# A change to a kernel

A Trainium2 kernel in raw Bass. Each change is traced through the code before it is run; then its result is given, and at the end why.

## The inputs

From the reference program:

~~~python
D_MODEL = 1024
BATCH = 1
SEQ = 128
DEPTH = 1
DEC_BATCH = 1
DEC_SEQ = 512
PAST_LEN = 128
GRID_W = 64
NA_HEADS = 8
NA_HEAD_DIM = 64
NA_WIDTH = NA_HEADS * NA_HEAD_DIM
NA_KH = 8
NA_KW = 16
NA_QB = 16
NA_KB = NA_QB + NA_KW
NA_SCALE = NA_HEAD_DIM ** -0.5
Q_BLOCK = 128
M_HEADS = 4
M_DK = 128
M_DV = 128
M_WIDTH = M_HEADS * M_DV
M_CHUNK = 128
M_SCALE = M_DK ** -0.5
M_F_BIAS_LO = 3.0
M_F_BIAS_HI = 6.0
CONV_WIDTH = 512
CONV_K = 3
D_FF = ((8 * D_MODEL // 3 + 255) // 256) * 256
N_BRANCH = 3
N_MOD = 6
EPS = 1e-6
NEG = -1e30
SPLITS = ([NA_WIDTH] * 3
          + [M_HEADS * M_DK, M_HEADS * M_DK, M_WIDTH, M_WIDTH, 2 * M_HEADS, 2 * M_HEADS]
          + [CONV_WIDTH] * 3
          + [N_BRANCH * D_MODEL])
D_IN = sum(SPLITS)
SPLIT_IDX = np.cumsum(SPLITS)[:-1].tolist()
kernel_name = 'hybrid_na_mlstm_conv_diffusion_step'
~~~

The reference program's inputs, by name, type and shape:

~~~text
x_prompt: float32 [1, 128, 1024]
x_sample: float32 [1, 512, 1024]
c: float32 [1, 1024]
cache_k: float32 [1, 1, 8, 128, 64]
cache_v: float32 [1, 1, 8, 128, 64]
state_C: float32 [1, 1, 2, 4, 128, 128]
state_n: float32 [1, 1, 2, 4, 128]
state_m: float32 [1, 1, 2, 4]
c_ctx: float32 [1024]
w_ada: float32 [1, 1024, 6144]
b_ada: float32 [1, 6144]
g_pre_mix: float32 [1, 1024]
g_post_mix: float32 [1, 1024]
g_pre_ffn: float32 [1, 1024]
g_post_ffn: float32 [1, 1024]
w_in: float32 [1, 1024, 8208]
b_gate: float32 [1, 3072]
m_b_i: float32 [1, 2, 4]
m_b_f: float32 [1, 2, 4]
na_rpb: float32 [1, 8, 15, 31]
m_norm_g: float32 [1, 512]
conv_w: float32 [1, 3, 512]
w_br_na: float32 [1, 512, 1024]
w_br_m: float32 [1, 512, 1024]
w_br_cv: float32 [1, 512, 1024]
w_out: float32 [1, 1024, 1024]
w_ffn_gate: float32 [1, 1024, 2816]
w_ffn_up: float32 [1, 1024, 2816]
w_ffn_down: float32 [1, 2816, 1024]
~~~

## The kernel

This version passes the check below. Parts that the changes do not touch are left out, as marked.

~~~python
import concourse.bass as bass
from concourse import mybir
from contextlib import ExitStack
F32 = mybir.dt.float32
F32R = mybir.dt.float32r
ALU = mybir.AluOpType
ACT = mybir.ActivationFunctionType
X = mybir.AxisListType.X
P = 128
D = 1024
KD = D // P
CTX, LAT = 128, 512
T = LAT + CTX
HT = T // 2
TT = T // P
EPS = 1e-6
HEADS, DH = 8, 64
GRID, ROWS = 64, LAT // 64
QB, KB, KW = 16, 32, 16
NQB = GRID // QB
# ... lines 21 to 25 left out
CH = LAT // P
RW = 36
FF = 2816
FK = FF // P
UW = 256
BIG = 1e30
ROOM = 212832
NA_SCALE = DH ** -0.5
M_SCALE = DK ** -0.5
C_NAQ, C_NAK, C_NAV, C_MQ, C_MK, C_MV, C_MO, C_MIF = 0, 512, 1024, 1536, 2048, 2560, 3072, 3584
C_CB, C_CC, C_CX, C_GATE = 3600, 4112, 4624, 5136
R_BADA, R_GPM, R_GPF, R_BG, R_MG, R_CW, R_C = 0, 48, 56, 64, 88, 92, 104
NROWS = 120
DOWN_TILES = [2] + [4] * ((FK - 2) // 4)
# ... lines 40 to 48 stand in the diff
        for p in range(2):
            u.append((kind, p, KD, UW))
# ... lines 51 to 67 stand in the diff
                u.append(("out", (c, h, r), 4, 512))
# ... lines 69 to 75 left out
UNITS = weight_units()
BLOCKS_HELD = 4
def parts_of(n):
    kind, _, kc, w = UNITS[n]
    return 1 if kind == "mif" else kc * w // 1024
BLOCKS = [(n, p) for n in range(len(UNITS)) for p in range(parts_of(n))]
# ... lines 82 to 88 stand in the diff
    return KD, P
UNIT_OF = {(k, w): n for n, (k, w, _, _) in enumerate(UNITS)}
NA_UNITS = ([("lat", hp, j) for hp in (0, 1) for j in range(NQB)] + [("ctx", 0, 0)]
            + [("lat", hp, j) for hp in (2, 3) for j in range(NQB)] + [("ctx", 1, 0)])
ML_UNITS = []
# ... lines 94 to 96 left out
for st in range(CH):
    for dr in range(2):
# ... lines 99 to 106 stand in the diff
        g = len(groups)
        groups.append(dict(kind=kind, unit=unit, what=what, eng=drain_engine(kind, what),
                           bank=g % 4 if bank is None else bank))
        plan.append(("group", g))
        return g
    def tiles(n):
        kind = UNITS[n][0]
# ... lines 114 to 117 left out
    def use(n, *parts):
        split_to(BLOCK_OF[n, parts[0]] + BLOCKS_HELD)
        for p in parts:
            plan.append(("use", BLOCK_OF[n, p]))
    def split_to(end):
        while ahead[0] < min(end, len(BLOCKS)):
            if UNITS[BLOCKS[ahead[0]][0]][0] == "mif":
                plan.append(("zero", ahead[0]))
            plan.append(("split", ahead[0]))
# ... lines 127 to 135 stand in the diff
            if UNITS[n][:2] == ("cc", 0) and j == 0:
                plan.append(("mstat",))
            if UNITS[n][:2] == ("cx", 0) and j == 0:
                plan.append(("mexp",))
            if UNITS[n][:2] == ("cx", 0) and j == 3:
# ... lines 141 to 146 stand in the diff
            x = groups[-1]
            if x["kind"] == "cx" and x["what"][1] == 1:
                held.append(("conv", UNITS[n][1], x["what"][0]))
            kind, turn = x["kind"], {"v": ("vt", 3), "mv": ("mvt", 2)}.get(x["kind"])
# ... lines 151 to 191 stand in the diff
                for s in range(N + 2):
# ... lines 193 to 200 left out
        if kind == "mo" and which == 1:
# ... lines 202 to 209 stand in the diff
                               (10, 11, 12, 13, 14))):
# ... lines 211 to 231 left out
        group(k, UNIT_OF[(k, i)], f, h, bank=(4 if k == "fu" else 0) + 2 * h + f)
# ... lines 233 to 277 left out
PLAN, GROUPS, _rounds = make_plan()
# ... lines 279 to 284 left out
def drains(eng, g):
    return sum(1 for x in GROUPS[:g + 1] if x["eng"] == eng)
def last_user(bank, g):
    prev = [i for i in range(g) if GROUPS[i]["bank"] == bank]
    return prev[-1] if prev else None
# ... lines 290 to 296 stand in the diff
    kind, which = UNITS[n][:2]
# ... lines 298 to 300 left out
def lo_engine(b):
    return "V" if BLOCKS[b][0] <= UNIT_OF[("mif", 0)] else "P"
# ... lines 303 to 311 stand in the diff
    LAST[(_x["kind"], UNITS[_x["unit"]][1] if _x["kind"] not in ("kout",) else 0, _x["what"])] = _g
def gid(kind, which, *what):
    return LAST[(kind, which, what)]
def program(nc, a, out):
    ctx = ExitStack()
    with ctx:
        base = (nc.sbuf_base + 31) // 32 * 32
        ctx.enter_context(nc.sbuf_tensor("whole", [P, ROOM // 4], F32))
        def at(name, shape, offset, dt=F32):
            size = 4
            for n in shape[1:]:
                size *= n
            assert offset + size <= ROOM, name
            return nc.alloc_sbuf_tensor_at(name, shape, dt, offset=base + offset)
        def chain(start, *items):
            got = []
            for name, shape, dt in items:
                got.append(at(name, shape, start, dt))
                size = 4
                for n in shape[1:]:
                    size *= n
                start += (size + 31) // 32 * 32
            return got, start
        (raw, w_hi, w_lo, h_hi, h_lo), R0 = chain(
# ... lines 336 to 350 stand in the diff
            ("braw", [P, 2, 512], F32), ("sx", [P, 2, 2, NKEY], F32), ("pt", [P, 2, 2, NKEY], F32))
        MQ = ROOM - 10240 * 3 - 10336
        assert _e <= MQ, _e
        (mq, mk, mv, att), _ = chain(
            MQ, ("mq", [P, MH, T], F32), ("mk", [P, MH, T], F32), ("mv", [P, TT, MH, 129], F32),
            ("att", [P, 4, T], F32))
        xt = at("xt", [P, TT, D], R1)
        xnt = at("xnt", [P, KD, T], R1 + 20480)
# ... lines 359 to 364 stand in the diff
            ("mcols", [P, TT, 4, 8], F32), ("dec", [P, 8, CH], F32), ("e_sb", [P, 2, 2, P], F32),
# ... lines 366 to 368 left out
        MG = _e - 5120 - 20480
# ... lines 370 to 373 left out
        st = [at(f"stat{i}", [RW, T], R1 + 2560 * i) for i in range(7)]
# ... lines 375 to 383 stand in the diff
        h32 = at("h32", [P, 2, KD, P], _e)
        (ff, sg, y2, yb, yb_junk), _e = chain(
            R1 + 20480 + 8192, ("ff", [P, FK, T], F32), ("sg", [P, 4, HT], F32),
            ("y2", [P, TT, 512], F32), ("yb", [P, 2, 512], F32), ("yb_junk", [P, 512], F32))
# ... lines 388 to 393 stand in the diff
            return [sem(n) for n in names.split()]
        const_in, rows_in, kc_in, gb_in = sems("const_in rows_in kc_in gb_in")
# ... lines 396 to 411 stand in the diff
        f_neg, f_exp, f_ln, s_exp_in, s_exp, nat_rd, ms_tr, ms_rd, m_fin = sems(
            "f_neg f_exp f_ln s_exp_in s_exp nat_rd ms_tr ms_rd m_fin")
        ml_a, ml_dm, ml_e, ml_kw, ml_st, ml_b, ml_tmp, ml_c, ml_h = sems(
            "ml_a ml_dm ml_e ml_kw ml_st ml_b ml_tmp ml_c ml_h")
        conv_rd, bo_hid, bo_lod, merged_add = sems("conv_rd bo_hid bo_lod merged_add")
        mo_rd, hm_sq, hm_rstd, hm_nrm, hm_tr, hm_out = sems("mo_rd hm_sq hm_rstd hm_nrm hm_tr hm_out")
# ... lines 418 to 420 left out
        stored, c_out = sem("stored"), sems("c_out0 c_out1")
        block = ctx.enter_context(nc.Block())
        def half(h):
            return slice(h * HT, (h + 1) * HT)
        def tok(t):
            return slice(t * P, (t + 1) * P)
        def wait_release(eng, b, rnd=0):
            kind, value = RELEASE[b]
            eng.wait_ge(gemm_done if kind == "gemm" else part_done, value + GROUPS_A_ROUND * rnd)
        def wait_lo(eng, b, rnd=0):
# ... lines 431 to 437 left out
        def split_low(ve, eng, b, rnd=0):
# ... lines 439 to 448 left out
        def weight(buf, n, k, f=0):
# ... lines 450 to 456 stand in the diff
        def source(b, rnd=0):
            n, part = BLOCKS[b]
# ... lines 459 to 467 stand in the diff
            elif kind == "down":
                m, k0, c0 = "w_ffn_down", DOWN_FIRST[which[1]] + 2 * part, which[0] * 512
# ... lines 470 to 476 left out
            else:
                m = "w_in"
# ... lines 479 to 486 stand in the diff
                    src = bass.AP(a["rpb"].tensor, (2 * hp + i) * 1024 + (7 - r) * 64, [[1, QB], [1, 512]])
                    eng.dma_start(braw[QB * r:QB * (r + 1), i, :], src).then_inc(landed, 16)
        @block.sync
        def _(sp):
            sp.dma_start(cst[:, :], a["consts"]).then_inc(const_in, 16)
            sp.dma_start(rows[:, :], a["rows"]).then_inc(rows_in, 16)
            def load(b, rnd=0):
                if b >= BLOCKS_HELD:
                    wait_lo(sp, b - BLOCKS_HELD, rnd)
                mif = UNITS[BLOCKS[b][0]][0] == "mif"
                dst = raw_mif(b).rearrange("p (k w) -> p k w", k=KD) if mif else block_of(raw, b)
                sp.dma_start(dst, source(b, rnd)).then_inc(raw_in[b % BLOCKS_HELD], 16)
            def load_x(t):
                if t >= 2:
# ... lines 501 to 511 stand in the diff
                         a["cache_k"][0, 0].rearrange("h p d -> p h d")).then_inc(kc_in, 16)
            for step in PROGRAM:
# ... lines 514 to 521 left out
                elif step[0] == "na_end":
# ... lines 523 to 527 left out
                    sp.dma_start(out["v"][0, 0].rearrange("h s d -> s h d"),
# ... lines 529 to 534 stand in the diff
                    sp.wait_ge(ml_c, n + 1)
                    sp.dma_start(out["C"][0, 0, dr, 2 * hp:2 * hp + 2].rearrange("h d e -> d h e"),
                                 cout[:, n % 2, :, 0:128]).then_inc(c_out[n % 2], 16)
# ... lines 538 to 557 left out
        def _(pool):
            seen = [0]
            def link(ins):
                seen[0] += 1
                ins.then_inc(pool_order, 1)
                pool.wait_ge(pool_order, seen[0])
# ... lines 564 to 572 stand in the diff
                rstd(small[:, 8 + t:9 + t], small[:, t:t + 1], 1, D).then_inc(x_rstd, 1)
# ... lines 574 to 590 left out
            for step in PROGRAM:
# ... lines 592 to 596 left out
# ... lines 597 to 615 stand in the diff
# ... lines 616 to 628 left out
                elif step[0] == "mstat":
                    pool.wait_ge(stored, 32)
                    pool.wait_ge(na_out, len(NA_UNITS))
                    pool.dma_start(cl[:, :, 0:128],
# ... lines 633 to 645 stand in the diff
                    pool.wait_ge(act_drain, drains("A", step[1]))
# ... lines 647 to 671 left out
        def _(act):
            seen = [0]
            def link(ins):
                seen[0] += 1
                ins.then_inc(act_order, 1)
                act.wait_ge(act_order, seen[0])
# ... lines 678 to 683 stand in the diff
# ... lines 684 to 712 left out
            def drain(g, rnd=0):
# ... lines 714 to 781 left out
                elif kind == "mo":
                    f, h = x["what"]
# ... lines 784 to 792 stand in the diff
                    if which:
                        act.wait_ge(dve_drain, drains("V", gid("fu", which - 1, f, h)) + DRAINS_A_ROUND * rnd)
                    nc.scalar.activation(sg[:, 2 * f + h, :], bank, ACT.Silu).then_inc(act_drain, 1)
                elif kind in ("out", "down"):
# ... lines 797 to 804 left out
# ... lines 805 to 812 stand in the diff
# ... lines 813 to 832 left out
                elif step[0] == "use":
# ... lines 834 to 836 left out
                    if UNITS[n][:2] == ("gate", (1, 0)) and part == 0:
# ... lines 838 to 846 stand in the diff
# ... lines 847 to 923 left out
        def _(dve):
            seen = [0]
            def link(ins):
                seen[0] += 1
                ins.then_inc(dve_order, 1)
                dve.wait_ge(dve_order, seen[0])
# ... lines 930 to 941 left out
            def drain(g, rnd=0):
# ... lines 943 to 998 left out
                elif kind == "br":
# ... lines 1000 to 1005 left out
                    dve.wait_ge(dve_drain, drains("V", g))
                    if b == 2:
# ... lines 1008 to 1039 stand in the diff
                    tile = ff[:, 2 * which + f, half(h)] if isinstance(rnd, int) else \
                        ff[:, :, :].rearrange("p k t -> p (k t)")[:, bass.ds((2 * which + f) * T + h * HT
                                                                             + rnd * (2 * T), HT)]
                    nc.vector.tensor_tensor(tile, bank, sg[:, 2 * f + h, :], ALU.mult).then_inc(dve_drain, 1)
            dve.wait_ge(cols_tr, 1)
# ... lines 1045 to 1053 stand in the diff
                    with dve.Fori(0, FF_ROUNDS) as rnd:
# ... lines 1055 to 1081 left out
                elif step[0] == "use":
# ... lines 1083 to 1085 left out
                    if UNITS[n][:2] == ("gate", (1, 0)) and part == 0:
# ... lines 1087 to 1092 stand in the diff
                        nc.vector.tensor_tensor(h_lo[:, k, :], xnt[:, k, :], h_hi[:, k, :].bitcast(F32),
                                                ALU.subtract).then_inc(h_lod, 1)
# ... lines 1095 to 1339 left out
        def _(pe):
            def bank_free(g, rnd=0):
                prev = last_user(GROUPS[g]["bank"], g)
                if prev is not None:
                    e = GROUPS[prev]["eng"]
                    pe.wait_ge(act_drain if e == "A" else dve_drain, drains(e, prev) + DRAINS_A_ROUND * rnd)
            def three(dst, wh, wl, xh, xl, first, last):
                nc.tensor.matmul(dst, wh, xh, start=first, stop=False)
                nc.tensor.matmul(dst, wh, xl, start=False, stop=False)
                return nc.tensor.matmul(dst, wl, xh, start=False, stop=last)
# ... lines 1350 to 1352 left out
            def group(g, rnd=0):
                x = GROUPS[g]
                kind, n, what = x["kind"], x["unit"], x["what"]
                which = UNITS[n][1]
# ... lines 1357 to 1380 stand in the diff
                        ins = nc.tensor.transpose(full[:, i * P:(i + 1) * P], vg[:, 4 * c + i, :], ident)
# ... lines 1382 to 1392 left out
                else:
# ... lines 1394 to 1396 left out
                    for k in range(UNITS[n][2]):
                        if kind == "br":
                            xh, xl = bo_hi, bo_lo
# ... lines 1400 to 1407 stand in the diff
            def part(kind, c, t, i):
# ... lines 1409 to 1429 left out
                return ins
# ... lines 1431 to 1437 stand in the diff
                        for s in FF_BODY:
# ... lines 1439 to 1454 left out
                elif step[0] == "kc":
                    pe.wait_ge(kc_in, 16)
                    pe.wait_ge(xt_act, 4)
# ... lines 1458 to 1467 stand in the diff
                    _, sub, s = step
# ... lines 1469 to 1577 left out
                elif step[0] == "hm" and step[1] == 2:
# ... lines 1579 to 1585 left out
# ... lines 1586 to 1591 stand in the diff
                    for hh in range(2):
# ... lines 1593 to 1598 left out
# ... lines 1599 to 1605 stand in the diff
    c[:, 256:384] = np.where(s < t, BIG, 0)
    for y, j in enumerate((0, 1, 3)):
        q = j * QB + QB - 1 - np.arange(P)[:, None] % QB
# ... lines 1609 to 1617 stand in the diff
# ... lines 1618 to 1643 left out
~~~

## The check

Each version is built for the chip and then run in the instruction-level simulator with its race detector on. The run must end, and the outputs must be finite and agree with the reference within bounds. A version can fail by a data race, a semaphore race, a deadlock, NaN or inf, wrong values, a read of memory that it has not written, or a refusal by the build. The simulator fills memory that was never written with NaN and refuses most reads of bytes that still belong to an earlier tile. The race detector takes semaphore waits and drains, with what follows from them, as order. Queue order serves between TensorE's matmuls and transposes, except in the row-tile case below; on another engine it does not order a compute instruction's write after an earlier compute instruction's read, whatever the distance. It also counts as data races, when nothing orders them, two engines on one PSUM bank and 32-partition quadrant, reads included; two matmuls from different row tiles of one tiling mode into one bank and quadrant; and two Pool instructions in which different Q7 cores both read or both write the same 16 partitions, the cores being counted from each operand's start partition. A wait on an engine's compute instruction covers its earlier compute instructions. Most reads of SBUF or PSUM bytes last written under another tensor's name are refused, padding included.

## Change 1, to the kernel above

~~~diff
--- before.py
+++ after.py
@@ -40,9 +40,6 @@
 DOWN_FIRST = [sum(DOWN_TILES[:i]) for i in range(len(DOWN_TILES))]
 def weight_units():
     u = []
-    ada = lambda which, i: ("ada", (which, i), KD, UW)
-    for i in range(4):
-        u += [ada(1, i), ada(0, i)]
     for p in range(2):
         u += [("q", p, KD, UW), ("k", p, KD, UW), ("v", p, KD, UW)]
     for kind in ("mq", "mk", "mv"):
@@ -51,17 +48,12 @@
     u.append(("mif", 0, KD, P))
     for p in range(2):
         u += [("cc", p, KD, UW), ("cx", p, KD, UW), ("cb", p, KD, UW)]
-    late = {2: [[(4, i)] for i in range(4)], 0: [[(3, i)] for i in range(4)],
-            1: [[(2, i), (5, i)] for i in range(4)]}
     for b in (2, 0, 1):
         if b == 0:
             u += [("mo", 0, KD, UW), ("mo", 1, KD, UW)]
         for i in range(4):
             u.append(("gate", (b, i), KD, UW))
-            extra = [ada(*x) for x in late[b][i]]
-            u += extra[:1]
             u.append(("br", (b, i), 4, UW))
-            u += extra[1:]
     for r in range(2):
         for c in range(2):
             for h in range(2):
@@ -82,7 +74,7 @@
 BLOCK_OF = {np_: b for b, np_ in enumerate(BLOCKS)}
 def block_shape(b):
     kind, _, kc, w = UNITS[BLOCKS[b][0]]
-    if kind in ("ada", "br"):
+    if kind == "br":
         return 4, UW
     if kind in ("out", "down"):
         return 2, 512
@@ -99,8 +91,24 @@
         for hp in range(2):
             ML_UNITS.append((st if dr == 0 else CH - 1 - st, dr, hp, st == 0, st == CH - 1))
 def drain_engine(kind, what):
-    return "V" if kind in ("cx", "cb", "br", "mif", "vt", "mvt", "ada_col", "fu", "kout", "out", "down") else "A"
+    return "V" if kind in ("cx", "cb", "br", "mif", "vt", "mvt", "fu", "kout", "out", "down") else "A"
 FIRST_DOWN = ([0, 1], [2, 3, 4])
+ADA = (1, 0, 4, 3, 2, 5)
+def late_ada():
+    late = [[("ada_load", 8), ("ada_load", 9)], []]
+    for idx in range(2, len(ADA)):
+        for kp in range(KD // 2):
+            u = 4 * idx + kp
+            last = kp == KD // 2 - 1
+            late.append([("ada", idx, kp)] + [("ada_row", idx)] * last)
+            late.append([("ada_load", u + 2)] if u + 2 < 24 else [])
+            if last and ADA[idx] in (4, 3):
+                late.append([("ada_fold", idx)])
+            elif last:
+                late += [[("ada_wide", idx, q)] for q in range(4)]
+            else:
+                late.append([])
+    return late
 def make_plan():
     plan, groups = [], []
     def group(kind, unit, *what, bank=None):
@@ -127,9 +135,13 @@
             ahead[0] += 1
     held = []
     side = []
+    late = late_ada()
     def unit(n):
+        if n == 0:
+            use(0, 0, 1)
+            plan.append(("unit0",))
         for j, emit in enumerate(tiles(n)):
-            if j % 2 == 0 and j // 2 < parts_of(n):
+            if n and j % 2 == 0 and j // 2 < parts_of(n):
                 use(n, j // 2)
             if UNITS[n][:2] == ("br", (1, 3)) and j == 0:
                 plan.append(("out_split", 0, 6))
@@ -141,6 +153,8 @@
                 plan.append(("mcols",))
             if side:
                 plan.extend(side.pop(0))
+            if late and UNITS[n][0] in ("gate", "br") and UNITS[n][1] >= (0, 1) and UNITS[n][1][0] < 2:
+                plan.extend(late.pop(0))
             if held:
                 plan.append(held.pop())
             emit()
@@ -151,41 +165,32 @@
             if turn and x["what"] in ((1, 0), (1, 1)):
                 for c in range(turn[1]):
                     group(turn[0], n, x["what"][1], c)
+    plan.append(("xnorm",))
+    for k in range(KD):
+        plan.append(("xturn", k))
+    for kp in range(KD // 2):
+        plan.append(("ada", 0, kp))
+    plan.append(("ada_row", 0))
+    plan.append(("ada", 1, 0))
+    plan.append(("ada_fold", 0))
+    for kp in range(1, KD // 2):
+        plan.append(("ada", 1, kp))
     split_to(2)
-    plan.append(("xnorm",))
-    for n in range(8):
-        use(n, 0, 1)
-        group("ada_row", n)
-        if n < 4:
-            plan.extend([("xturn", 2 * n), ("xturn", 2 * n + 1)])
-        if n:
-            group("ada_col", n - 1)
-        if n in (2, 4, 6):
-            plan.append(("h", n // 2 - 1))
-        if n in (3, 5, 7):
-            plan.append(("hsplit", n // 2 - 1))
-    group("ada_col", 7)
-    plan += [("h", 3), ("hsplit", 3)]
+    plan += [("ada_row", 1), ("ada_fold", 1)]
+    for i in range(KD // 2):
+        plan += [("h", i), ("hsplit", i)]
     plan.append(("kc",))
     plan.append(("bias0",))
-    n = 8
-    pending = []
+    n = 0
     while UNITS[n][0] != "out":
         kind, which = UNITS[n][0], UNITS[n][1]
-        if kind == "ada":
-            use(n, 0, 1)
-            group("ada_row", n)
-            pending.append(n)
-        else:
-            if kind == "mif":
-                for s in side:
-                    plan.extend(s)
-                side = []
-                group("kout", n)
-                plan.append(("na_end",))
-            unit(n)
-            while pending:
-                group("ada_col", pending.pop(0))
+        if kind == "mif":
+            for s in side:
+                plan.extend(s)
+            side.clear()
+            group("kout", n)
+            plan.append(("na_end",))
+        unit(n)
         if kind == "v":
             if which == 0:
                 N = len(NA_UNITS)
@@ -202,8 +207,7 @@
             for c in range(TT + 2):
                 side.append([("hm", 1, c)] * (c < TT) + [("hm", 2, c - 2)] * (c >= 2))
         n += 1
-    while pending:
-        group("ada_col", pending.pop(0))
+    assert not late
     plan += [("out_split", 6, 8), ("out_start",)]
     slots = {}
     for t, times in enumerate(((0, 1, 2, 3, 5), (2, 3, 4, 5, 7), (4, 5, 6, 7, 9), (9, 10, 10, 11, 12),
@@ -290,7 +294,7 @@
 def release_of(b):
     n, p = BLOCKS[b]
     by_column = block_shape(b) == (KD, P)
-    mine = [g for g, x in enumerate(GROUPS) if x["unit"] == n and x["kind"] not in ("ada_col", "vt", "mvt", "kout")
+    mine = [g for g, x in enumerate(GROUPS) if x["unit"] == n and x["kind"] not in ("vt", "mvt", "kout")
             and (not by_column or x["what"][0] == p)]
     if mine:
         return "gemm", max(mine) + 1
@@ -303,9 +307,6 @@
 def lo_ready(b):
     e = lo_engine(b)
     return e, sum(1 for i in range(b + 1) if lo_engine(i) == e)
-ADA = [n for n, u in enumerate(UNITS) if u[0] == "ada"]
-def ada_slot(n):
-    return ADA.index(n) % 2
 RELEASE = [release_of(b) for b in range(len(BLOCKS))]
 LAST = {}
 for _g, _x in enumerate(GROUPS):
@@ -336,15 +337,14 @@
             0, ("raw", [P, BLOCKS_HELD, 1024], F32), ("w_hi", [P, BLOCKS_HELD, 1024], F32R),
             ("w_lo", [P, BLOCKS_HELD, 1024], F32R),
             ("h_hi", [P, KD, T], F32R), ("h_lo", [P, KD, T], F32R))
-        (cst, cols, mod, half_bg, cond, sil, small, adarow, gbias, neghalf), R1 = chain(
-            R0, ("cst", [P, 736], F32), ("cols", [P, NROWS], F32), ("mod", [P, 4, KD, 2], F32),
-            ("half_bg", [P, 24], F32), ("cond", [P, KD, 4], F32R), ("sil", [P, 16], F32),
-            ("small", [P, 64], F32), ("adarow", [4, 2, UW], F32), ("gbias", [RW, 3], F32),
+        (cst, cols, mod, half_bg, cond, small, adarow, gbias, neghalf), R1 = chain(
+            R0, ("cst", [P, 488], F32), ("cols", [P, NROWS], F32), ("mod", [P, 4, KD, 2], F32),
+            ("half_bg", [P, 24], F32), ("cond", [P, KD, 32], F32), ("small", [P, 64], F32), ("adarow", [P, 512], F32), ("gbias", [RW, 3], F32),
             ("neghalf", [P, 8], F32))
         ident = cst[:, 0:128]
         mask_m = cst[:, 128:384].rearrange("p (d t) -> p d t", d=2)
         mask_na = cst[:, 384:480].rearrange("p (y k) -> p y k", y=3)
-        sel = cst[0:4, 480:736].rearrange("p (c m) -> p c m", c=2)
+        sel = cst[:, 480:484]
         (naq, nak, vtok, kct, vg, bm, braw, sx, pt), _e = chain(
             R1, ("naq", [P, 4, T], F32), ("nak", [P, 4, T], F32), ("vtok", [P, 10, 512], F32),
             ("kct", [P, 4, CTX], F32), ("vg", [P, 9, P], F32), ("bm", [P, 3, 2, NKEY], F32),
@@ -359,6 +359,8 @@
         rows = at("rows", [NROWS, P], R1 + 61440)
         kcr = at("kcr", [P, 512], R1 + 62464)
         junk = at("junk", [P, D], MQ)
+        ada1 = at("ada1", [P, KD, D], 16384)
+        ada0 = at("ada0", [P, KD, D], ROOM - 32768)
         (bo_hi, bo_lo, cl, cout, hsum, mnat, mcols, dec, e_sb, st_sb, kw_sb, tmp_sb, num_sb, merged, gt), _e = chain(
             R1, ("bo_hi", [P, 4, T], F32R), ("bo_lo", [P, 4, T], F32R), ("cl", [P, 8, 129], F32),
             ("cout", [P, 2, 2, 129], F32), ("hsum", [P, TT, 512], F32), ("mnat", [RW, T], F32),
@@ -375,9 +377,9 @@
         mo = at("mo", [P, MH, T], MQ)
         hmt = at("hmt", [P, MH, T], MQ + 10240)
         g1 = at("g1", [P, 2, D], MQ + 20480)
-        bb1 = at("bb1", [P, 2, D], MQ + 20480 + 10336)
+        adaw = [at(f"adaw{i}", [P, 2, D], o) for i, o in enumerate((MQ + 20480 + 10336, R1 + 20480 + 8192))]
+        bb = at("bb", [P, 2, 2, 512], MG - 8256)
         g2 = at("g2", [P, 2, D], R1 + 20480)
-        bb2 = at("bb2", [P, 2, D], R1 + 20480 + 8192)
         x1 = at("x1", [P, TT, D], R1)
         (xb, xn, junk2), _e = chain(
             R1 + 20480 + 8192 + 27648, ("xb", [P, 2, D], F32), ("xn", [P, 2, D], F32), ("junk2", [P, D], F32))
@@ -388,6 +390,10 @@
         assert _e <= ROOM
         ps = ctx.enter_context(nc.psum_tensor("ps", [P, 8, 512], F32))
         A = [ps[:, 4 + i, :] for i in range(4)]
+        def ada_bank(idx):
+            return idx if idx < 2 else 7
+        def fold_of(idx):
+            return ps[:, 2 + idx, 0:16] if idx < 2 else ps[:, 6, 16 * idx:16 * idx + 16]
         def sem(name):
             return ctx.enter_context(nc.semaphore(name))
         def sems(names):
@@ -396,16 +402,18 @@
         x_in = [sem(f"x_in{t}") for t in range(TT)]
         raw_in = [sem(f"raw_in{i}") for i in range(BLOCKS_HELD)]
         vc_in, br0_in, br_in, state_in = sems("vc_in br0_in br_in state_in")
-        bc1_in, bc2_in = sems("bc1_in bc2_in")
+        bb_in, bb_zero = sems("bb_in bb_zero")
+        ada_in = [sem(f"ada_in{i}") for i in range(4)]
+        ada_mm, ada_rd, ada_sum, ada_fd, ada_wd, ada_wrd = sems("ada_mm ada_rd ada_sum ada_fd ada_wd ada_wrd")
         xb_in = sems("xb_in0 xb_in1")
         hi_done, lo_by = sem("hi_done"), dict(V=sem("lo_by_vector"), P=sem("lo_by_pool"))
         mif_zero = sem("mif_zero")
         gemm_done, part_done, act_drain, dve_drain = sems("gemm_done part_done act_drain dve_drain")
         act_order, dve_order, pool_order = sems("act_order dve_order pool_order")
-        cols_tr, cols_rd, cond_hi, cond_rd, kc_tr, kc_rd = sems("cols_tr cols_rd cond_hi cond_rd kc_tr kc_rd")
+        cols_tr, cols_rd, cond_zero, cond_rd, kc_tr, kc_rd = sems("cols_tr cols_rd cond_zero cond_rd kc_tr kc_rd")
         x_sq, x_rstd, x_nrm, xl_tr, xc_tr = sems("x_sq x_rstd x_nrm xl_tr xc_tr")
         xt_dve, xt_act, xc_dve = sems("xt_dve xt_act xc_dve")
-        mod_in, h_aff, h_hid, h_lod = sems("mod_in h_aff h_hid h_lod")
+        mod_in, h_aff, h_aff_pool, h_hid, h_lod = sems("mod_in h_aff h_aff_pool h_hid h_lod")
         bias_rd, bias_zero, mv_ones = sems("bias_rd bias_zero mv_ones")
         na_sc, na_add, na_max, na_exp, na_prob, na_tr, na_pt, na_pv, na_out = sems(
             "na_sc na_add na_max na_exp na_prob na_tr na_pt na_pv na_out")
@@ -450,7 +458,7 @@
             kind = UNITS[n][0]
             if kind == "br":
                 return block_of(buf, BLOCK_OF[n, 0])[:, k, f * P:(f + 1) * P]
-            if kind in ("ada", "out", "down"):
+            if kind in ("out", "down"):
                 per = block_shape(BLOCK_OF[n, 0])[0]
                 return block_of(buf, BLOCK_OF[n, k // per])[:, k % per, :]
             return block_of(buf, BLOCK_OF[n, f])[:, k, :]
@@ -459,9 +467,7 @@
             kind, which = UNITS[n][:2]
             kc, w = block_shape(b)
             k0, c0 = 0, 0
-            if kind == "ada":
-                m, k0, c0 = "w_ada", 4 * part, which[0] * D + which[1] * UW
-            elif kind == "br":
+            if kind == "br":
                 m, c0 = ("w_br_na", "w_br_m", "w_br_cv")[which[0]], which[1] * UW
             elif kind == "out":
                 m, k0, c0 = "w_out", 4 * which[1] + 2 * part, which[0] * 512
@@ -479,8 +485,13 @@
                 c0 = dict(q=C_NAQ, k=C_NAK, v=C_NAV, mq=C_MQ, mk=C_MK, mv=C_MV, mo=C_MO, cc=C_CC, cx=C_CX,
                           cb=C_CB)[kind] + which * UW + part * P
             return a[m][0, k0 * P:(k0 + kc) * P, c0:c0 + w].rearrange("(k p) w -> p k w", p=P)
-        def row_to_all(name, c0):
-            return bass.AP(a[name].tensor, c0, [[0, P], [1, D]])
+        def ada_source(m, k):
+            return a["w_ada"][0, k * P:(k + 1) * P, m * D:(m + 1) * D]
+        def ada_tile(u):
+            idx, kp = divmod(u, KD // 2)
+            if idx < 2:
+                return (ada1, ada0)[idx][:, 2 * kp:2 * kp + 2, :]
+            return adaw[u % 2]
         def load_bias(eng, landed, hp):
             for i in range(2):
                 for r in range(ROWS):
@@ -501,11 +512,18 @@
                     sp.wait_ge(x1_rd, t - 1)
                 src = a["x_sample"][0, tok(t), :] if t < CH else a["x_prompt"][0]
                 sp.dma_start(xb[:, t % 2, :], src).then_inc(xb_in[t % 2], 16)
-            load(0)
-            load(1)
+            def load_ada(u):
+                idx, kp = divmod(u, KD // 2)
+                for i in range(2):
+                    sp.dma_start(ada_tile(u)[:, i, :], ada_source(ADA[idx], 2 * kp + i)).then_inc(ada_in[u % 4], 16)
             for t in range(TT):
                 src = a["x_sample"][0, tok(t), :] if t < CH else a["x_prompt"][0]
                 sp.dma_start(xt[:, t, :], src).then_inc(x_in[t], 16)
+            for u in range(7):
+                load_ada(u)
+            load(0)
+            load(1)
+            load_ada(7)
             load(2)
             load(3)
             sp.dma_start(kcr[:, :].rearrange("p (h d) -> p h d", h=HEADS),
@@ -529,6 +547,15 @@
                                  vtok[:, 8, :].rearrange("p (h d) -> p h d", h=HEADS)).then_inc(stored, 16)
                 elif step[0] == "kc":
                     load_bias(sp, br0_in, 0)
+                elif step[0] == "ada_load":
+                    u = step[1]
+                    if u == 8:
+                        sp.wait_ge(bo_lod, 8)
+                    elif u == 9:
+                        sp.wait_ge(hm_tr, TT)
+                    else:
+                        sp.wait_ge(ada_mm, u - 1)
+                    load_ada(u)
                 elif step[0] == "ml" and step[1] == 1 and ML_UNITS[step[2]][0] == CH:
                     n = step[2]
                     _, dr, hp, _, _ = ML_UNITS[n]
@@ -564,9 +591,9 @@
             def rstd(dst, src, width, n):
                 link(nc.gpsimd.tensor_scalar(dst, src, 1.0 / n, EPS, ALU.mult, ALU.add))
                 return nc.gpsimd.tensor_tensor(dst, dst, neghalf[:, 0:width], ALU.pow)
+            nc.gpsimd.memset(cond[:, :, :], 0.0).then_inc(cond_zero, 1)
             link(nc.gpsimd.memset(neghalf[:, :], -0.5))
             nc.gpsimd.memset(bm[:, :, :, 256:NKEY], 0.0).then_inc(bias_zero, 1)
-            nc.gpsimd.memset(mv[:, :, :, 128:129], 1.0).then_inc(mv_ones, 1)
             pool.dma_start(gbias[:, :], a["gbias"]).then_inc(gb_in, 16)
             for t in range(TT):
                 pool.wait_ge(x_sq, t + 1)
@@ -597,19 +624,17 @@
                 elif step[0] == "split" and lo_engine(step[1]) == "P":
                     split_low(nc.gpsimd, pool, step[1])
                 elif step[0] == "h":
-                    i = step[1]
-                    pool.wait_ge(xt_act, i + 1)
-                    pool.wait_ge(xt_dve, i + 1)
-                    pool.wait_ge(xc_dve, i // 2 + 1)
-                    pool.wait_ge(mod_in, i + 1)
-                    pool.wait_ge(dve_drain, drains("V", gid("ada_col", (0, i))))
-                    for k in (2 * i, 2 * i + 1):
-                        for c, sl in ((0, slice(0, LAT)), (1, slice(LAT, T))):
-                            ins = nc.gpsimd.tensor_scalar(xnt[:, k, sl], xnt[:, k, sl], mod[:, 0, k, c:c + 1],
-                                                          mod[:, 1, k, c:c + 1], ALU.mult, ALU.add)
-                        ins.then_inc(h_aff, 1)
+                    k = 2 * step[1] + 1
+                    pool.wait_ge(xt_act, step[1] + 1)
+                    pool.wait_ge(xc_dve, step[1] // 2 + 1)
+                    pool.wait_ge(mod_in, 2)
+                    for c, sl in ((0, slice(0, LAT)), (1, slice(LAT, T))):
+                        ins = nc.gpsimd.tensor_scalar(xnt[:, k, sl], xnt[:, k, sl], mod[:, 0, k, c:c + 1],
+                                                      mod[:, 1, k, c:c + 1], ALU.mult, ALU.add)
+                    ins.then_inc(h_aff_pool, 1)
                 elif step[0] == "bias0":
                     pool.wait_ge(h_lod, KD)
+                    nc.gpsimd.memset(mv[:, :, :, 128:129], 1.0).then_inc(mv_ones, 1)
                     pool.dma_start(vtok[:, 9, :].rearrange("p (h d) -> p h d", h=HEADS),
                                    a["cache_v"][0, 0].rearrange("h p d -> p h d")).then_inc(vc_in, 16)
                     bias(0)
@@ -633,13 +658,16 @@
                                    a["state_C"][0, 0].rearrange("a h d e -> d (a h) e")).then_inc(state_in, 16)
                     pool.dma_start(cl[:, :, 128], a["state_n"][0, 0].rearrange("a h d -> d (a h)"),
                                    allow_slow_non_contiguous=True).then_inc(state_in, 16)
-                elif step == ("use", BLOCK_OF[UNIT_OF[("gate", (1, 0))], 0]):
-                    pool.wait_ge(bo_lod, 8)
-                    pool.dma_start(bb1[:, 0, :], row_to_all("b_ada", 2 * D)).then_inc(bc1_in, 16)
-                    pool.dma_start(bb1[:, 1, :], row_to_all("g_post_mix", 0)).then_inc(bc1_in, 16)
-                    pool.wait_ge(hm_tr, TT)
-                    pool.dma_start(bb2[:, 0, :], row_to_all("b_ada", 5 * D)).then_inc(bc2_in, 16)
-                    pool.dma_start(bb2[:, 1, :], row_to_all("g_post_ffn", 0)).then_inc(bc2_in, 16)
+                elif step == ("ada_load", 8):
+                    pool.wait_ge(hm_sq, TT)
+                    nc.gpsimd.memset(bb[64:P, :, 0, :], 0.0).then_inc(bb_zero, 1)
+                    for j, (m, name) in enumerate(((2, "g_post_mix"), (5, "g_post_ffn"))):
+                        for half_ in range(2):
+                            src = bass.AP(a["b_ada"].tensor, m * D + half_ * 512, [[0, 32], [1, 512]])
+                            pool.dma_start(bb[32 * half_:32 * half_ + 32, j, 0, :], src).then_inc(bb_in, 16)
+                        for q in range(4):
+                            src = bass.AP(a[name].tensor, (q % 2) * 512, [[0, 32], [1, 512]])
+                            pool.dma_start(bb[32 * q:32 * q + 32, j, 1, :], src).then_inc(bb_in, 16)
                 elif step[0] == "group" and GROUPS[step[1]]["kind"] == "mo":
                     x = GROUPS[step[1]]
                     f, h = x["what"]
@@ -678,6 +706,8 @@
             def split_hi(b, rnd=0):
                 s = b % BLOCKS_HELD
                 act.wait_ge(raw_in[s], 16 * (b // BLOCKS_HELD + 1) + 16 * rnd)
+                if b < BLOCKS_HELD and isinstance(rnd, int):
+                    act.wait_ge(ada_mm, 4)
                 if b >= BLOCKS_HELD:
                     wait_release(act, b - BLOCKS_HELD, rnd)
                 if UNITS[BLOCKS[b][0]][0] == "mif":
@@ -784,9 +814,6 @@
                     act.wait_ge(gemm_done, g + 1)
                     act.wait_ge(ml_h, len(ML_UNITS))
                     nc.scalar.activation(mo[:, 2 * which + f, half(h)], bank, ACT.Tanh, scale=0.5).then_inc(act_drain, 1)
-                elif kind == "ada_row":
-                    act.wait_ge(gemm_done, g + 1)
-                    nc.scalar.activation(adarow[:, ada_slot(n), :], ps[0:4, x["bank"], 0:UW], ACT.Copy).then_inc(act_drain, 1)
                 elif kind == "fg":
                     f, h = x["what"]
                     act.wait_ge(gemm_done, g + 1 + GROUPS_A_ROUND * rnd)
@@ -805,8 +832,9 @@
                     ins.then_inc(done, 1)
                     act.wait_ge(done, t + 1)
             act.wait_ge(cols_rd, 1)
-            link(nc.scalar.activation(sil[:, :], cols[:, R_C:R_C + 16], ACT.Silu))
-            nc.scalar.activation(cond[:, :, 0:2], sil[:, :].rearrange("p (c k) -> p k c", c=2), ACT.Copy).then_inc(cond_hi, 1)
+            act.wait_ge(cond_zero, 1)
+            nc.scalar.activation(cond[:, :, 0:2], cols[:, R_C:R_C + 16].rearrange("p (c k) -> p k c", c=2),
+                                 ACT.Silu).then_inc(cond_rd, 1)
             for step in PROGRAM:
                 if step[0] == "ff_loop":
                     with act.Fori(0, FF_ROUNDS) as rnd:
@@ -838,9 +866,15 @@
                         branch_hi(hmt, gid("br", (0, 3), 1, 1), (hm_out, TT), 8)
                 elif step[0] == "group":
                     drain(step[1])
+                elif step[0] == "ada_row" and ADA[step[1]] not in (2, 5):
+                    idx = step[1]
+                    act.wait_ge(ada_mm, 4 * idx + 4)
+                    if idx:
+                        act.wait_ge(ada_fd, idx)
+                    nc.scalar.activation(adarow[:, :], ps[:, ada_bank(idx), :], ACT.Copy).then_inc(ada_rd, 1)
                 elif step[0] == "hsplit":
                     for k in (2 * step[1], 2 * step[1] + 1):
-                        act.wait_ge(h_aff, k + 1)
+                        act.wait_ge(h_aff_pool if k % 2 else h_aff, k // 2 + 1)
                         nc.scalar.activation(h_hi[:, k, :], xnt[:, k, :], ACT.Copy).then_inc(h_hid, 1)
                 elif step[0] == "na":
                     _, sub, s = step
@@ -1008,32 +1042,6 @@
                         nc.vector.tensor_copy(mg, v).then_inc(merged_add, 1)
                     else:
                         nc.vector.tensor_tensor(mg, mg, v, ALU.add).then_inc(merged_add, 1)
-                elif kind == "ada_col":
-                    m, i = which
-                    if m in (2, 5):
-                        gd, bb, landed = (g1, bb1, bc1_in) if m == 2 else (g2, bb2, bc2_in)
-                        dve.wait_ge(landed, 32)
-                        if m == 5:
-                            for s in c_out:
-                                dve.wait_ge(s, 64)
-                        cc = slice(i * UW, (i + 1) * UW)
-                        v = gd[:, :, cc]
-                        nc.vector.tensor_tensor(v, full.rearrange("p (c w) -> p c w", c=2),
-                                                bb[:, 0:1, cc].to_broadcast([P, 2, UW]), ALU.add).then_inc(dve_drain, 1)
-                        dve.wait_ge(dve_drain, drains("V", g))
-                        link(nc.vector.tensor_tensor(v, v, bb[:, 1:2, cc].to_broadcast([P, 2, UW]), ALU.mult))
-                    else:
-                        j = {1: 0, 0: 1, 4: 2, 3: 3}[m]
-                        v = mod[:, j, 2 * i:2 * i + 2, :]
-                        bc = cols[:, R_BADA + 8 * m + 2 * i:R_BADA + 8 * m + 2 * i + 2]
-                        nc.vector.tensor_tensor(v, full[:, 0:4].rearrange("p (k c) -> p k c", k=2),
-                                                bc.unsqueeze(2).to_broadcast([P, 2, 2]), ALU.add).then_inc(dve_drain, 1)
-                        dve.wait_ge(dve_drain, drains("V", g))
-                        if m in (1, 4):
-                            r = (R_GPM if m == 1 else R_GPF) + 2 * i
-                            nc.vector.scalar_tensor_tensor(
-                                v, v, 1.0, cols[:, r:r + 2].unsqueeze(2).to_broadcast([P, 2, 2]),
-                                ALU.add, ALU.mult).then_inc(mod_in, 1)
                 elif kind == "fu":
                     f, h = x["what"]
                     dve.wait_ge(act_drain, drains("A", gid("fg", which, f, h)) + DRAINS_A_ROUND * rnd)
@@ -1045,9 +1053,6 @@
             nc.vector.tensor_copy(cols[:, :], A[0][:, 0:NROWS]).then_inc(cols_rd, 1)
             dve.wait_ge(cols_rd, 1)
             link(nc.vector.tensor_scalar(half_bg[:, :], cols[:, R_BG:R_BG + 24], 0.5, None, ALU.mult))
-            dve.wait_ge(cond_hi, 1)
-            nc.vector.tensor_tensor(cond[:, :, 2:4], sil[:, :].rearrange("p (c k) -> p k c", c=2),
-                                    cond[:, :, 0:2].bitcast(F32), ALU.subtract).then_inc(cond_rd, 1)
             written = set()
             for step in PROGRAM:
                 if step[0] == "ff_loop":
@@ -1087,6 +1092,54 @@
                         branch_lo(hmt, 8)
                 elif step[0] == "group":
                     drain(step[1])
+                elif step[0] == "ada_fold":
+                    idx = step[1]
+                    m = ADA[idx]
+                    dve.wait_ge(ada_fd, idx + 1)
+                    v = mod[:, idx, :, :]
+                    bc = cols[:, R_BADA + 8 * m:R_BADA + 8 * m + 8]
+                    ins = nc.vector.tensor_tensor(v, fold_of(idx).rearrange("p (k c) -> p k c", c=2),
+                                                  bc.unsqueeze(2).to_broadcast([P, KD, 2]), ALU.add)
+                    if m in (1, 4):
+                        link(ins)
+                        r = R_GPM if m == 1 else R_GPF
+                        ins = nc.vector.scalar_tensor_tensor(
+                            v, v, 1.0, cols[:, r:r + 8].unsqueeze(2).to_broadcast([P, KD, 2]), ALU.add, ALU.mult)
+                    ins.then_inc(mod_in, 1)
+                elif step[0] == "ada_row" and ADA[step[1]] in (2, 5):
+                    idx = step[1]
+                    j = idx - 4
+                    dve.wait_ge(ada_mm, 4 * idx + 4)
+                    dve.wait_ge(bb_zero, 1)
+                    dve.wait_ge(bb_in, 16 * 12)
+                    if j == 0:
+                        dve.wait_ge(ada_fd, 4)
+                    else:
+                        dve.wait_ge(ada_wd, 4)
+                    link(nc.vector.tensor_tensor(adarow[:, :], ps[:, ada_bank(idx), :], bb[:, j, 0, :], ALU.add))
+                    nc.vector.tensor_tensor(adarow[:, :], adarow[:, :], bb[:, j, 1, :], ALU.mult).then_inc(ada_sum, 1)
+                elif step[0] == "ada_wide":
+                    _, idx, q = step
+                    j = idx - 4
+                    w = 4 * j + q
+                    dve.wait_ge(ada_wd, w + 1)
+                    if w == 4:
+                        for s in c_out:
+                            dve.wait_ge(s, 64)
+                    half_, c = divmod(q, 2)
+                    nc.vector.tensor_copy((g1, g2)[j][:, c, half_ * 512:half_ * 512 + 512], A[w % 2]).then_inc(ada_wrd, 1)
+                elif step[0] == "out_start":
+                    dve.wait_ge(ada_wrd, 8)
+                    dve.wait_ge(mod_in, 4)
+                elif step[0] == "h":
+                    k = 2 * step[1]
+                    dve.wait_ge(xt_dve, step[1] + 1)
+                    dve.wait_ge(xc_dve, step[1] // 2 + 1)
+                    dve.wait_ge(mod_in, 2)
+                    for c, sl in ((0, slice(0, LAT)), (1, slice(LAT, T))):
+                        ins = nc.vector.tensor_scalar(xnt[:, k, sl], xnt[:, k, sl], mod[:, 0, k, c:c + 1],
+                                                      mod[:, 1, k, c:c + 1], ALU.mult, ALU.add)
+                    ins.then_inc(h_aff, 1)
                 elif step[0] == "hsplit":
                     for k in (2 * step[1], 2 * step[1] + 1):
                         dve.wait_ge(h_hid, k + 1)
@@ -1357,24 +1410,7 @@
                 full = ps[:, x["bank"], :]
                 if kind not in ("out", "down"):
                     bank_free(g, rnd)
-                if kind == "ada_row":
-                    for k in range(KD):
-                        nc.tensor.matmul(full[0:4, 0:UW], cond[:, k, :], weight(w_hi, n, k), start=(k == 0), stop=False)
-                        ins = nc.tensor.matmul(full[0:4, 0:UW], cond[:, k, :], weight(w_lo, n, k), start=False,
-                                               stop=(k == KD - 1))
-                elif kind == "ada_col":
-                    m = which[0]
-                    rowg = next(i for i in range(g - 1, -1, -1) if GROUPS[i]["kind"] == "ada_row" and GROUPS[i]["unit"] == n)
-                    pe.wait_ge(act_drain, drains("A", rowg))
-                    ar = adarow[:, ada_slot(n), :]
-                    if m in (2, 5):
-                        for c in range(2):
-                            ins = nc.tensor.matmul(full[:, c * UW:(c + 1) * UW], sel[:, c, :], ar, start=True, stop=True)
-                    else:
-                        for k in range(2):
-                            ins = nc.tensor.matmul(full[:, 2 * k:2 * k + 2], ar[:, k * P:(k + 1) * P], sel[:, :, 0],
-                                                   start=True, stop=True)
-                elif kind == "vt":
+                if kind == "vt":
                     f, c = what
                     pe.wait_ge(act_drain, drains("A", gid("v", which, f, 1)))
                     for i in range(4 if c < 2 else 1):
@@ -1400,8 +1436,6 @@
                             pe.wait_ge(bo_lod, 4 * (2, 0, 1).index(which[0]) + k + 1)
                         else:
                             xh, xl = h_hi, h_lo
-                            if n == 8:
-                                pe.wait_ge(h_lod, k + 1)
                         ins = three(full[:, 0:HT], weight(w_hi, n, k, f), weight(w_lo, n, k, f), xh[:, k, half(h)], xl[:, k, half(h)],
                                     k == 0, k == UNITS[n][2] - 1)
                 ins.then_inc(gemm_done, 1)
@@ -1431,7 +1465,6 @@
             pe.wait_ge(const_in, 16)
             pe.wait_ge(rows_in, 16)
             nc.tensor.transpose(A[0][:, 0:NROWS], rows[:, :], ident[0:NROWS, 0:NROWS]).then_inc(cols_tr, 1)
-            pe.wait_ge(cond_rd, 1)
             for step in PROGRAM:
                 if step[0] == "ff_loop":
                     with pe.Fori(0, FF_ROUNDS) as rnd:
@@ -1458,10 +1491,59 @@
                     for i in range(4):
                         ins = nc.tensor.transpose(A[1][:, i * P:(i + 1) * P], kcr[:, i * P:(i + 1) * P], ident)
                     ins.then_inc(kc_tr, 1)
+                elif step[0] == "ada":
+                    _, idx, kp = step
+                    u = 4 * idx + kp
+                    pe.wait_ge(ada_in[u % 4], 32 * (u // 4 + 1))
+                    if u == 0:
+                        pe.wait_ge(cond_rd, 1)
+                    if u == 8:
+                        pe.wait_ge(hm_out, TT)
+                    if kp == 0 and idx in (3, 4):
+                        pe.wait_ge(ada_rd, idx)
+                    if kp == 0 and idx == 5:
+                        pe.wait_ge(ada_sum, 1)
+                    for i in range(2):
+                        for half_ in range(2):
+                            q = 32 * (2 * i + half_)
+                            ins = nc.tensor.matmul(ps[q:q + 32, ada_bank(idx), :], cond[:, 2 * kp + i, :],
+                                                   ada_tile(u)[:, i, half_ * 512:half_ * 512 + 512],
+                                                   start=(kp == 0), stop=(kp == KD // 2 - 1))
+                    ins.then_inc(ada_mm, 1)
+                elif step[0] == "ada_fold":
+                    idx = step[1]
+                    pe.wait_ge(ada_rd, idx + 1)
+                    dst = fold_of(idx)
+                    for k in range(KD):
+                        half_, o = divmod(k * P, 512)
+                        ins = nc.tensor.matmul(dst[:, 2 * k:2 * k + 2], adarow[:, o:o + P], sel[:, 2 * half_:2 * half_ + 2],
+                                               start=True, stop=True)
+                    ins.then_inc(ada_fd, 1)
+                elif step[0] == "ada_wide":
+                    _, idx, q = step
+                    w = 4 * (idx - 4) + q
+                    pe.wait_ge(ada_sum, idx - 3)
+                    if w >= 2:
+                        pe.wait_ge(ada_wrd, w - 1)
+                    nc.tensor.matmul(A[w % 2], sel[:, q:q + 1].to_broadcast([P, P]), adarow[:, :],
+                                     start=True, stop=True).then_inc(ada_wd, 1)
+                elif step[0] == "unit0":
+                    mine = [g for g, x in enumerate(GROUPS) if x["unit"] == 0]
+                    for g in mine:
+                        bank_free(g)
+                    for k in range(KD):
+                        pe.wait_ge(h_lod, k + 1)
+                        for g in mine:
+                            f, h = GROUPS[g]["what"]
+                            ins = three(ps[:, GROUPS[g]["bank"], 0:HT], weight(w_hi, 0, k, f), weight(w_lo, 0, k, f),
+                                        h_hi[:, k, half(h)], h_lo[:, k, half(h)], k == 0, k == KD - 1)
+                            if k == KD - 1:
+                                ins.then_inc(gemm_done, 1)
                 elif step[0] == "use":
                     block_ready(step[1])
                 elif step[0] == "group":
-                    group(step[1])
+                    if GROUPS[step[1]]["unit"]:
+                        group(step[1])
                 elif step[0] == "part":
                     part(*step[1:]).then_inc(part_done, 1)
                 elif step[0] == "na":
@@ -1586,6 +1668,8 @@
                     ins.then_inc(hm_tr, 1)
                 elif step[0] == "out_start":
                     pe.wait_ge(hm_out, TT)
+                    pe.wait_ge(ada_wrd, 8)
+                    pe.wait_ge(mod_in, 4)
                 elif step[0] == "turn2":
                     t = step[1]
                     pe.wait_ge(xn_rd, t + 1)
@@ -1599,7 +1683,7 @@
                         ins.then_inc(n2_tr, 1)
 def constants():
     import numpy as np
-    c = np.zeros((P, 736), np.float32)
+    c = np.zeros((P, 488), np.float32)
     c[:, 0:128] = np.eye(P)
     s, t = np.arange(P)[:, None], np.arange(P)[None, :]
     c[:, 128:256] = np.where(s > t, BIG, 0)
@@ -1609,9 +1693,9 @@
         k = KSTART[j] + np.arange(KB)[None, :]
         lo = np.clip(q - KW // 2, 0, GRID - KW)
         c[:, 384 + y * KB:384 + (y + 1) * KB] = np.where((k >= lo) & (k < lo + KW), 0, -BIG)
-    for v in range(2):
-        c[v, 480 + v * P:480 + (v + 1) * P] = 1
-        c[v + 2, 480 + v * P:480 + (v + 1) * P] = 1
+    for q in range(4):
+        for v in range(2):
+            c[32 * q + v, 480 + 2 * (q % 2) + v] = 1
     return c
 _WEIGHTS = ["w_ada", "w_in", "w_br_na", "w_br_m", "w_br_cv", "w_out", "w_ffn_gate", "w_ffn_up", "w_ffn_down"]
 _PLAIN = ["x_prompt", "x_sample", "cache_k", "cache_v", "state_C", "state_n", "b_ada", "g_post_mix", "g_post_ffn"]
~~~

### Trace

**Step 1. Hunks in order.**
- The plan drops the `ada` units. `late_ada`, `unit0`, `ada`, `ada_row`, `ada_fold` and `ada_wide` appear, and `ada_col` goes.
- Layout: `cst` has 488 columns, `cond` is `[P, KD, 32]`, `adarow` is `[P, 512]`. New names are `ada1`, `ada0`, `adaw0/1` and `bb`.
- PSUM: `ada_bank` is 0, 1 or 7, and folds go to banks 2, 3 and 6.
- Semaphores: `bb_in`, `bb_zero`, four `ada_in`, `ada_mm`, `ada_rd`, `ada_sum`, `ada_fd`, `ada_wd`, `ada_wrd`, `cond_zero`, `h_aff_pool`.
- SP issues `load_ada`. Pool zeroes `cond`, takes odd `h` chunks, moves the `mv` ones and loads `bb`.
- ACT guards `split_hi`, builds `cond` and copies `adarow`. DVE folds, copies wide rows and takes even `h` chunks.
- PE gets the new matmuls, and its `cond_rd` wait moves from before the program to `u == 0`. `constants` gets a new `sel`.

**Step 2. Space.** R0 is 3·16384 + 2·20480 = 90112. The constants chain is 1952+480+256+96+1024+256+2048+32+32 = 6176, so R1 = 96288, 160 bytes lower than before. MQ is 212832−30720−10336 = 171776. `ada1` covers 16384..49152, exactly `w_hi` and `w_lo`. `ada0` covers 180064..212832. `xt`, `xnt`, `rows` and `kcr` end near R1+64512 = 160800, and `junk` ends at 175872. Neither meets `ada0`. Space closes.

**Step 3. Is `ada1` overwritten too early?** Blocks 0 to 3 write `w_hi` on ACT after `act.wait_ge(ada_mm, 4)`. The fourth `ada` step reads tile u = 3, the last of `ada1`. The low halves are made from the high halves. The code that makes the low halves wait on `hi_done` is left out. The printed guard orders the ACT write.

**Step 4. Is `ada0` overwritten too early?** The `mv` ones memset now follows `pool.wait_ge(h_lod, KD)`. `h_lod` follows `h_aff`, which needs `mod_in` 2, hence `ada_fd` 2, `ada_rd` 2 and `ada_mm` 8. All of `ada0` has been read by then. This is closed by `pool.wait_ge(h_lod, KD)`.

**Step 5. Matmul shapes and bits.** Each `ada` step writes `ps[q:q+32, bank, :]` with q = 0, 32, 64, 96 for (i, half) = (0,0), (0,1), (1,0), (1,1). Stationary is 128×32 and moving is 128×512 fp32, so the output is one 2 KiB bank. `start` clears bits per bank and quadrant, so the four groups do not clear each other. All use the full row span, so no two row tiles meet. `sel` has ones at partitions 32q+v, column 2(q%2)+v, so a fold adds quadrants 0 and 2 for the first half and 1 and 3 for the second. For k = 4, `divmod(512, 512)` gives half 1, o = 0. The sums are right. The zeros in `cond` come before the Silu write through `cond_zero`.

**Step 6. The moved `cond_rd` wait.** PE transposes `rows` into `A[0]`, DVE copies it out, and `xturn` may now reach A banks before `cond_rd`. ACT still waits on `cols_rd` before its program. The x squares come in the program after that wait, or on DVE after its `cols_rd` wait. Pool's `x_rstd` needs `x_sq`. The `xturn` waits are left out, but the normalised x comes through that chain, so no fault is shown.

**Step 7. First trips of the loads.** SP runs

`for u in range(7): load_ada(u)`

with no wait anywhere in `load_ada`. Each call issues two DMAs, each `.then_inc(ada_in[u % 4], 16)`. The increments are:
- `ada_in[0]`: u = 0 (+32) and u = 4 (+32).
- `ada_in[1]`: u = 1 and u = 5.
- `ada_in[2]`: u = 2 and u = 6.
- `ada_in[3]`: u = 3 and u = 7, the latter after `load(0)` and `load(1)`, which wait on nothing for b < 4.

PE waits `pe.wait_ge(ada_in[u % 4], 32 * (u // 4 + 1))`. For u = 0 that is 32 on `ada_in[0]`. Can u = 4's increments meet it? Four DMAs on that semaphore are in flight together. Sixteen from one DMA of u = 0 and sixteen from one of u = 4 make 32, and so do mixtures of engine increments. The Trainium skill's DMA page says two DMAs in flight sharing a semaphore can satisfy a wait before the earlier one has landed, and that one queue does not order their completion. Nothing orders load 4 after the u = 0 wait. SP never waits on `ada_mm` for u < 8. The u = 4 wait at 64 is a full total and is sound, but those at 32 for u = 0..3 are not. In consequence `ada1[:, 0:2]` may be read before it lands.

**Step 8. Later loads.** For u = 10, SP waits `ada_mm` ≥ 9, so u = 8 has been read and slot 0 is free. `ada_in[2]` wants 96, and u = 2 and u = 6 were consumed long before. For u = 8, SP waits `bo_lod` 8, which follows the early steps. The ring of two tiles is sound.

**Step 9. Late steps.** `late` holds 2+8+8+12+12 = 42 entries. Units (0,1)..(0,3) and (1,0)..(1,3) give 24+32 = 56 tiles, so `assert not late` holds. The `hm` side list of 8 entries is drained over the 8 tiles of gate and br (0,0), ahead of `u == 8`'s `hm_out` wait. No deadlock appears.

**Step 10. Banks 6 and 7 and `adarow`.** Fold 2 sits at late entry 9 and fold 3 at entry 17. Between them PE runs gate (0,3) tile 0, whose `bank_free` waits on DVE's drain of br (0,2). That drain comes after DVE's fold 2 read, so the bank 6 write is ordered. Bank 7 restarts wait on `ada_rd` 3 and 4, then `ada_sum` 1. `adarow` rewrites wait on `ada_fd` or on `ada_wd` 4. `adaw1` lies inside `hsum` and waits on `hm_tr` TT.

**Step 11. `bb`.** Six DMAs for each of two gates give 12, and the wait is 16·12, the full total. The memset of partitions 64..127, column 0, touches no bytes of those DMAs. Its region at MG−8256 lies over mLSTM temporaries whose exact shapes are left out. `hm_sq` TT guards it.

**Step 12. Weighing.** The step 7 fault is present on every schedule, because the increments are never ordered against the PE wait. It also comes first, at the first `ada` step. It should show as a semaphore race, with the unlanded read of `ada1` as the same fault's data side.

Verdict before the run: it fails with a semaphore race (chance of passing: 23 in 100).

### Result

The version failed with a semaphore race.

~~~text
SemaphoreRace: PE (I-4193) waits for semaphore $119 ada_in0 >= 32, which can be met by SP (I-136) (incremented it to 16), SP (I-137) (incremented it to 32) and also by SP (I-144) (incremented it to 48), SP (I-145) (incremented it to 64): on hardware the wait may pass after either.
~~~

## Trying a fix

Step 7 found this fault. In the message PE waits for `ada_in0` ($119) >= 32; I-136 and I-137 are tile 0's DMAs, I-144 and I-145 tile 4's. One cure is a semaphore each for tiles 0 to 7. Eight in rotation supply that, keep the early loads, and cure `ada_in1` to `ada_in3` too.

~~~diff
--- before.py
+++ after.py
@@ -404,5 +404,5 @@
         vc_in, br0_in, br_in, state_in = sems("vc_in br0_in br_in state_in")
         bb_in, bb_zero = sems("bb_in bb_zero")
-        ada_in = [sem(f"ada_in{i}") for i in range(4)]
+        ada_in = [sem(f"ada_in{i}") for i in range(8)]
         ada_mm, ada_rd, ada_sum, ada_fd, ada_wd, ada_wrd = sems("ada_mm ada_rd ada_sum ada_fd ada_wd ada_wrd")
         xb_in = sems("xb_in0 xb_in1")
@@ -516,5 +516,5 @@
                 idx, kp = divmod(u, KD // 2)
                 for i in range(2):
-                    sp.dma_start(ada_tile(u)[:, i, :], ada_source(ADA[idx], 2 * kp + i)).then_inc(ada_in[u % 4], 16)
+                    sp.dma_start(ada_tile(u)[:, i, :], ada_source(ADA[idx], 2 * kp + i)).then_inc(ada_in[u % 8], 16)
             for t in range(TT):
                 src = a["x_sample"][0, tok(t), :] if t < CH else a["x_prompt"][0]
@@ -1495,5 +1495,5 @@
                     _, idx, kp = step
                     u = 4 * idx + kp
-                    pe.wait_ge(ada_in[u % 4], 32 * (u // 4 + 1))
+                    pe.wait_ge(ada_in[u % 8], 32 * (u // 8 + 1))
                     if u == 0:
                         pe.wait_ge(cond_rd, 1)
~~~

Each early wait at 32 now counts only its own two DMAs. Tile 8 reuses `ada_in0` after `bo_lod` 8, tile 9 after `hm_tr`, and tile u from 10 on after `ada_mm` u - 1, all later than PE's previous wait on that semaphore. Totals become 32, 64 and 96. Four more semaphores should fit. The main risk is a hidden fault in the left-out `xturn` waits or in the bytes under `bb`. Chance of passing: 75 in 100.

The patched version failed with a data race.

~~~text
RaceCondition: Serialization hazard (Pool instruction with Q7 core 4 writing SBUF partitions 64-79 then Pool instruction with Q7 core 0 writing SBUF partitions 64-79): the earlier instruction is Pool instruction #158 and engine Pool is only synchronized with Pool instructions through #155 when the current instruction issues; two Q7 cores both reading, or both writing, the same 16 SBUF partitions at the same time can corrupt data and hang the Pool engine (seen on trn2 hardware). Make the Pool engine wait for the earlier instruction's completion before it issues the current one.
Earlier instruction:
I-805 :  PL TensorTensor wait:S[hi_done]>=60 out=[dt.float32r@w_lo_51_set+3072:[[4096, 128], [1, 1024]]] in=[dt.float32@raw_49_set+3072:[[4096, 128], [1, 1024]], dt.float32@w_hi_50_set+3072:[[4096, 128], [1, 1024]]] op=AluOpType.subtract  update:S[lo_by_pool]++1
Current instruction:
[cut]
~~~

### A second try, on top of the first

The semaphore race is gone; a fault it hid shows. Pool instruction #158 is I-805, a low-half subtract into `w_lo_51_set` from partition 0, so core 4 writes 64-79. The current instruction is cut from the message. It is likely `nc.gpsimd.memset(bb[64:P, :, 0, :], 0.0)`, added by the change: cores are counted from the operand's start, so core 0 writes 64-79. Pool is synchronized only through #155, and `hm_sq` does not cover #158. A later Pool subtract could meet the memset likewise. A memset of all 128 partitions gives every core its own sixteen and cures both sides, where a wait before it would cure one. The DMAs then rewrite zeroed bytes of partitions 0 to 63, so they must follow `bb_zero`.

~~~diff
--- before.py
+++ after.py
@@ -661,5 +661,6 @@
                 elif step == ("ada_load", 8):
                     pool.wait_ge(hm_sq, TT)
-                    nc.gpsimd.memset(bb[64:P, :, 0, :], 0.0).then_inc(bb_zero, 1)
+                    nc.gpsimd.memset(bb[:, :, 0, :], 0.0).then_inc(bb_zero, 1)
+                    pool.wait_ge(bb_zero, 1)
                     for j, (m, name) in enumerate(((2, "g_post_mix"), (5, "g_post_ffn"))):
                         for half_ in range(2):
~~~

The memset starts at partition 0, so core 4 writes 64-79 in both instructions, and in later full-height ones. The added wait orders the twelve DMAs after the zeros and cannot deadlock, since it waits only on the memset just issued. The newly zeroed bytes were already written by the DMAs after `hm_sq` TT. The remaining risk is an older user of the bytes under `bb`, or a fault in the late steps, which may not have been reached. Chance of passing: 77 in 100.

The patched version passed the check.

The last run bears out both repairs together: with eight semaphores and the full-height memset the version passes. No run tested the second patch without the first, and the patched version was not run on a chip. The patch cures both faults and keeps the change. At `bb` Pool now waits for `bb_zero` before it issues the twelve DMAs. The message cuts off the current instruction; that it was the `bb` memset is inferred from its start partition and borne out by this run. Both tries also rest on left-out lines: those that raise `bo_lod` and `hm_sq`, and the earlier users of the bytes under `bb`.

## Why change 1 failed

The Trainium skill's DMA page gives the first rule: when DMAs in flight share a semaphore, each adds up to 16 separate engine increments and completions are unordered, so only the full total names what has landed. Before the change the `ada` weights came as blocks, and `load` ran `wait_lo(sp, b - BLOCKS_HELD, rnd)` before it reused a semaphore of `raw_in`; the first eight calls of `load_ada` had no such wait. A chip could be harmed too: the matmul could read `ada1[:, 0:2, :]` before it lands.

The second rule concerns Pool. Each Q7 core serves sixteen partitions counted from the operand's start, and the cores do not wait for one another between instructions, as the Trainium skill's GPSIMD page says of consecutive Pool instructions. Two writes, or two reads, of the same sixteen partitions by different cores therefore need a completion wait or an explicit drain between them, even when their bytes differ. Before the change Pool filled `bb1` and `bb2` by DMA alone, with no memset there that started at partition 64. This hazard is real on trn2 as well.

The trace in hindsight. The forecast before the run was right, and step 7 decided it.

Step 9, "2+8+8+12+12 = 42 entries", is false: each `kp` appends three lists, and the last `kp` of idx 4 and of idx 5 appends six, so the count is 2+12+12+15+15 = 56, exactly the 56 tiles.

Step 10, "Fold 2 sits at late entry 9 and fold 3 at entry 17", is false: counted from 0 they are 13 and 25. Its "gate (0,3) tile 0" then waits for a drain before the fold; tile 1 likely carries the order.

Steps 3, 6, 9 and 11 rested partly on left-out lines. Step 11 looked at the bytes and the count of `bb` and missed the second fault: its Pool memset started at partition 64 beside full-height Pool instructions. The first try did not foresee it either, and its run exposed it.

To carry over. When several DMA loads rotate over a few semaphores, check that the increments of the load reusing a semaphore are ordered after the consumer's wait for the previous load on it, or after the increments which that wait counts; otherwise the intermediate count names neither load. When a Pool instruction starts at a partition other than 0, check which core serves each sixteen partitions in its Pool neighbours, even where the bytes are disjoint.
